# A change to a kernel

A Trainium2 kernel in raw Bass. Each change is traced through the code before it is run; then its result is given, and at the end why.

## The inputs

From the reference program:

~~~python
D_MODEL = 1024
BATCH = 1
SEQ = 1024
DEPTH = 2
N_EVEN = (DEPTH + 1) // 2
N_ODD = DEPTH // 2
DN_ALPHA = (2.0 * DEPTH) ** 0.25
DN_BETA = (8.0 * DEPTH) ** -0.25
RNN_WIDTH = D_MODEL // 2
RNN_HEADS = 8
RNN_HEAD_DIM = RNN_WIDTH // RNN_HEADS
CONV_WIDTH = 4
RG_C = 8.0
MLA_HEADS = 8
MLA_NOPE = 64
MLA_ROPE = 32
MLA_V = 64
MLA_Q_RANK = D_MODEL // 4
MLA_KV_RANK = D_MODEL // 8
MLA_WIDTH = MLA_HEADS * MLA_V
ROPE_THETA = 10000.0
Q_BLOCK = 128
AB_WIDTH = RNN_WIDTH + MLA_WIDTH
AB_IN = RNN_WIDTH + AB_WIDTH + MLA_Q_RANK + MLA_KV_RANK + MLA_ROPE
SSD_INNER = 2 * D_MODEL
SSD_HEAD_DIM = 64
SSD_HEADS = SSD_INNER // SSD_HEAD_DIM
SSD_GROUPS = 4
SSD_STATE = 128
SSD_CHUNK = 128
SSD_CONV_DIM = SSD_INNER + 2 * SSD_GROUPS * SSD_STATE
SSD_IN = SSD_INNER + SSD_CONV_DIM + SSD_HEADS
DEPTH_2 = 1
HEAD_DIM = 64
W_CONV = D_MODEL // 2
W_ATTN = D_MODEL - W_CONV
N_CONV_GROUPS = W_CONV // HEAD_DIM
N_ATTN_HEADS = W_ATTN // HEAD_DIM
CONV_K = 3
D_FF = 4 * D_MODEL
def setup_inputs(seed=0):
    out = dict(first_inputs(seed))
    for name, value in second_inputs(seed + 1).items():
        if name != "x":
            out[name + "_2"] = value
    return out
def setup_inputs(seed=0):
    import zlib
    import numpy as np
    out = dict(_drawn_inputs(seed))
    spreads = {}
    factors = {'ab_gate_a_b': 8.0,
     'ab_gate_x_b': 8.0,
     'mla_q_norm': 8.0,
     'mla_kv_norm': 8.0,
     'ssd_conv_b': 3.063,
     'g_ple_2': 39.678,
     'ab_conv_b': 2.729}
    for name, (base, spread) in spreads.items():
        noise = np.random.default_rng([zlib.crc32(name.encode()), seed]).standard_normal(out[name].shape)
        drawn = base * np.exp(spread * noise) if base else spread * noise
        out[name] = __import__('jax').numpy.asarray(drawn.astype(out[name].dtype))
    for name, factor in factors.items():
        out[name] = (out[name] * factor).astype(out[name].dtype)
    return out
~~~

## The kernel

This version passes the check below. Parts that the changes do not touch are left out, as marked.

~~~python
import concourse.bass as bass
from concourse import mybir
from contextlib import ExitStack
import numpy as np
F32 = mybir.dt.float32
F32R = mybir.dt.float32r
BF16 = mybir.dt.bfloat16
I32 = mybir.dt.int32
ALU = mybir.AluOpType
ACT = mybir.ActivationFunctionType
AX = mybir.AxisListType
P = 128
TOK = 1024
HB = 512
D = 1024
KT = D // P
# ... lines 17 to 22 left out
GROUPS, HPG, PDIM = 4, 8, 64
CHUNKS = TOK // P
SSD_HEADS = GROUPS * HPG
SB_SCALE = 64.0 ** -0.5
# ... lines 27 to 30 left out
N_SSD = 34
SSD_SLABS = 14
N_CORE = N_SSD + 7
N_IN2 = N_SSD + GROUPS * SSD_SLABS
# ... lines 35 to 46 left out
NVEC = _at
C_ID, C_AFTER, C_UPTO, C_ONES, C_BLK, C_NEGQ, C_NEGK, C_NOTLATER, C_NEGS = range(9)
# ... lines 49 to 55 stand in the diff
class Tally:
    def __init__(self, eng, sem, base=0):
        self.eng, self.sem, self.n, self.start = eng, sem, base, 0
    def __call__(self, ins):
        ins.then_inc(self.sem, 1)
        self.n = self.n + 1
    def wait(self):
        self.eng.wait_ge(self.sem, self.n)
    def loop(self, i, per):
        self.start, self.per = self.n, per
        self.n = i * per + self.start
    def end(self, times):
        self.n = self.start + self.per * times
def program(nc, x_t, pos, w, vec, rows, consts, p_t, out):
    ctx = ExitStack()
    with ctx:
        base = [(nc.sbuf_base + 127) // 128 * 128]
        def place(at, name, shape, dt):
            n = int(np.prod(shape[1:])) * (2 if dt == BF16 else 4)
            t = nc.alloc_sbuf_tensor_at(name, shape, dt, offset=at)
            return t, at + (n + 127) // 128 * 128
# ... lines 77 to 79 left out
        def sem(name):
            return ctx.enter_context(nc.semaphore(name))
        def region(specs):
            at, got = base[0], []
            for name, shape, dt in specs:
                t, at = place(at, name, shape, dt)
                got.append(t)
            assert at <= nc.sbuf_usable_end, (at, nc.sbuf_usable_end)
            return got, at
# ... lines 89 to 94 stand in the diff
        VC = sb("VC", [P, NVEC])
# ... lines 96 to 108 stand in the diff
            return pair(p).rearrange("p b t -> p (b t)")
        def col(name, j=0, n=1):
            return VC[:, VEC[name] + j:VEC[name] + j + n]
        (XCH, XCL, R, I_, A_, T_), _ = region([
# ... lines 113 to 115 left out
        (CQH, CQL, CKH, CKL, TRIG, K_, V_, MX, Q_), at = region([
            ("cq_hi", [P, 2, TOK], F32R), ("cq_lo", [P, 2, TOK], F32R), ("ckv_hi", [P, TOK], F32R),
            ("ckv_lo", [P, TOK], F32R), ("trig", [P, TOK], F32), ("mla_k", [P, 2, TOK], F32),
            ("mla_v", [P, 2, KT, P], F32), ("mla_mx", [P, 2, 8], F32), ("mla_q", [P, 2, TOK], F32)])
# ... lines 120 to 126 left out
        AN, _ = place(at, "angle", [P, 2, TOK], F32)
        (XR, TN, SQN, MU, RS), _ = region([
            ("x_again", [P, 2, TOK], F32), ("norm_t", [P, 2, TOK], F32), ("norm_sq", [P, 2, TOK], F32),
            ("norm_mu", [P, TOK], F32), ("norm_rs", [P, TOK], F32)])
        at = base[0]
        XS, at = place(at, "ssd_x", [P, 4, TOK], F32)
        YH, _ = place(base[0], "ssd_y_hi", [P, 4, TOK], F32R)
        YL, _ = place(at, "ssd_y_lo", [P, 4, TOK], F32R)
        Z, at = place(at, "ssd_z", [P, 4, TOK], F32)
        BT, at = place(at, "ssd_b", [P, TOK], F32)
        CT, at = place(at, "ssd_c", [P, TOK], F32)
        DTS, at = place(at, "ssd_dt", [P, 6, CHUNKS * SSD_HEADS], F32)
        AVH, _ = place(at, "ssd_a_upto_hi", [P, HPG, P], F32R)
        AV, at = place(at, "ssd_a_upto", [P, HPG, P], F32)
        E, at = place(at, "ssd_decay", [P, 2, HPG, P], F32)
        CV, _ = place(at, "ssd_conv", [P, 2, TOK], F32)
        XF, at = place(at, "ssd_xdt", [P, 2, HB], F32)
        XFD, at = place(at, "ssd_xdt_decayed", [P, 2, HB], F32)
        BK, at = place(at, "ssd_b_rows", [P, 2, P], F32)
        CB, at = place(at, "ssd_cb", [P, P], F32)
        ST, at = place(at, "ssd_state", [P, HB], F32)
        YR, at = place(at, "ssd_y_rows", [P, 2, HB], F32)
        AVL, at = place(at, "ssd_a_upto_lo", [P, HPG, P], F32R)
        AH, at = place(at, "ssd_a_hi", [P, CHUNKS * SSD_HEADS], F32R)
        AL, at = place(at, "ssd_a_lo", [P, CHUNKS * SSD_HEADS], F32R)
        assert at <= nc.sbuf_usable_end, at
# ... lines 153 to 168 stand in the diff
        PL, at = place(at, "ple_p_lo", [P, 2, TOK], F32R)
        assert at <= nc.sbuf_usable_end, at
# ... lines 171 to 176 left out
        s_w_hi = sem("w_hi_made")
        s_w_ready = sem("w_ready")
# ... lines 179 to 185 stand in the diff
        s_xhi = sem("x_hi_made")
        s_xlo = sem("x_split")
# ... lines 188 to 224 left out
        class Part:
            def __init__(self, sem, base):
                self.sem, self.base = sem, base
            def wait(self, eng, n):
                eng.wait_ge(self.sem, self.base + n)
        def norm_sems(center=False, bias=False, split=True, streamed=False):
# ... lines 231 to 235 left out
        ln2 = norm_sems(True, True, False)
        mix = norm_sems()
        mlp = norm_sems(streamed=True)
# ... lines 239 to 254 stand in the diff
        s_hv = sem("head_variance_steps")
        s_hr = sem("head_roots")
# ... lines 257 to 263 left out
        s_fe = sem("ffn_down_even_added")
# ... lines 265 to 323 left out
            def wait(self, eng, k):
                n = self.n0 + k
                eng.wait_ge(s_evac[n % 2], n // 2 + 1)
        class Down:
            def wait(self, eng, k):
                n = N_PLE - 4 + k // 2
                if k % 2 == 0:
                    eng.wait_ge(s_fe, 4 * FFN_BLOCKS - 4 + k // 2 + 2)
                else:
                    eng.wait_ge(s_evac[n % 2], n // 2 + 1)
        @block.tensor
        def _(pe):
            def product(outs, n, hi, lo, tiles=range(8), first=0, whole=None, ready=None):
                whole = whole or tiles
                slot = n % 2
                for k in tiles:
                    if ready is not None:
                        pe.wait_ge(ready[0], ready[1] + (k - first + 1))
                    for wt, acts in ((w_hi, (hi, lo)), (w_lo, (hi,))):
                        for a in acts:
                            for half in range(2):
                                mm = nc.tensor.matmul(
                                    outs[:, half, :], wt[:, slot, k, :], a[:, k - first, half * HB:(half + 1) * HB],
                                    start=(k == whole[0] and wt is w_hi and a is hi),
                                    stop=(k == whole[-1] and wt is w_lo))
                return mm
# ... lines 350 to 497 left out
            product(pair(N_DT % 2), N_DT, XH, XL, ready=(ln1["lo"].sem, ln1["lo"].base)).then_inc(s_slab, 1)
# ... lines 499 to 576 left out
            def out_slabs(n0, g):
                for q in range(4):
                    n = n0 + q
                    pe.wait_ge(s_w_ready, SSD_SLABS * g + (n + 1))
                    for e in range(2):
# ... lines 582 to 586 left out
                        mm = product(pair(2 + e), n, YH, YL, range(4 * e, 4 * e + 4), 4 * e,
                                     ready=(s_gl, 4 * g) if q == 0 and e == 0 else None)
# ... lines 589 to 614 left out
            def stream(n0, count, hi, lo, ready=None):
                for n in (n0, n0 + 1):
                    take(n)
                    product(pair(n % 2), n, hi, lo, ready=ready if n == n0 else None).then_inc(s_slab, 1)
                with pe.Fori(1, count // 2) as i:
                    for e in range(2):
                        n = n0 + e
# ... lines 622 to 687 stand in the diff
                    pe.wait_ge(s_hv, k - 1)
                for half in range(2):
                    mm = nc.tensor.matmul(PS[:, 4 + 2 * (k % 2) + half, :], CN[:, C_BLK, :], HQ[:, k % 2, half * HB:(half + 1) * HB],
# ... lines 691 to 694 left out
            def up(n0, dyn):
                for q in range(4):
                    n = n0 + q
                    pe.wait_ge(s_w_ready, 2 * dyn + (n + 1) if dyn is not None else n + 1)
                    pe.wait_ge(s_evac[n % 2], dyn + n // 2 if dyn is not None else n // 2)
                    product(pair(n % 2), n, XH, XL,
                            ready=(mlp["lo"].sem, mlp["lo"].base) if dyn is None and q == 0 else None).then_inc(s_slab, 1)
            def down(b, n0, turn, done):
                for q in range(4):
                    n = n0 + q
                    dyn = 0 if turn is None else 8 * turn
# ... lines 706 to 740 left out
            stream(N_PLE + 2, 8, XH, XL, (ple["lo"].sem, ple["lo"].base))
            norm_pe_streamed(fin)
        @block.scalar
        def _(act):
# ... lines 745 to 824 left out
            def exponentials(i, u, following):
                units = [(hf, j) for hf in range(2) for j in range(4 * (hf + 1))]
                for k, (hf, j) in enumerate(units):
                    q0 = max(0, j * P - hf * HB)
# ... lines 829 to 858 left out
            def norm_squares(s, k, streamed=True):
                if k >= 2:
                    s["ss"].wait(act, max(k - 2, 1) if streamed else k - 1)
                nc.scalar.activation(SQN[:, k % 2, :], H[:, k, :], ACT.Square).then_inc(s["sq"].sem, 1)
            def norm_root(s, eps, streamed=True):
# ... lines 864 to 867 left out
                    s["ss"].wait(act, KT)
                inverse_root(RS[:, :], flat(3), D, eps, s["v"].sem, s["v"].base, s["rs"].sem)
# ... lines 870 to 876 stand in the diff
                    else:
                        ready.wait(act, k + 1)
                    norm_squares(s, k, False)
                norm_root(s, EPS5 if bias else EPS6, False)
                for k in range(KT):
                    if not bias:
                        norm_hi(s, k)
# ... lines 884 to 889 stand in the diff
            norm_act(ln1, "ln1_b")
            act.wait_ge(s_slab, N_DT + 1)
            nc.scalar.activation(DTR[0:SSD_HEADS, :], flat(N_DT % 2)[0:SSD_HEADS, :], ACT.Copy).then_inc(s_evac[N_DT % 2], 1)
            act.wait_ge(s_dt, 1)
            e_, ab_ = AV[:, 0:2, :].rearrange("p a b -> p (a b)"), AV[:, 2:4, :].rearrange("p a b -> p (a b)")
            nc.scalar.activation(ab_, DTS[:, 0, :], ACT.Abs).then_inc(s_dta, 1)
            act.wait_ge(s_dta, 1)
            nc.scalar.activation(e_, ab_, ACT.Exp, scale=-1.0).then_inc(s_dta, 1)
            nc.scalar.activation(RW[:, 64:96], RW[:, 32:64], ACT.Exp).then_inc(s_dta, 1)
            nc.scalar.activation(AFTER_R[:, :], CN[:, C_AFTER, :], ACT.Copy).then_inc(s_dta, 1)
# ... lines 900 to 904 left out
            def silu_conv(n, q, g):
                act.wait_ge(s_evac[n % 2], (SSD_SLABS // 2) * g + n // 2 + 1)
                dst = BT[:, :] if q == 0 else CT[:, :] if q == 1 else XS[:, q - 2, :]
# ... lines 908 to 936 left out
            def after(g):
# ... lines 938 to 942 left out
                for m in range(4):
                    act.wait_ge(s_gt, 4 * g + (m + 1))
                    nc.scalar.activation(YH[:, m, :], CV[:, m % 2, :], ACT.Copy).then_inc(s_gh, 1)
# ... lines 946 to 953 left out
                silu_z(N_CORE + 13, 0, 0, g)
# ... lines 955 to 999 stand in the diff
                    if k >= 2:
                        act.wait_ge(s_hs, k - 1)
                    nc.scalar.activation(HQ[:, k % 2, :], src, ACT.Square).then_inc(s_hq, 1)
# ... lines 1003 to 1022 left out
            def up(b, n0, turn):
                dyn, cnt = (0, 4 * b) if turn is None else (16 * turn, 8 * turn + 4 * b)
# ... lines 1025 to 1076 left out
        def _(dve):
# ... lines 1078 to 1261 left out
                    v.tensor_tensor(XL[:, k, :], src, XH_f[:, k, :], ALU.subtract).then_inc(s["lo"].sem, 1)
# ... lines 1263 to 1366 left out
            def conv_tile(n, q, g, cg):
# ... lines 1368 to 1374 left out
                for d in (1, 2, 3):
                    ins = v.scalar_tensor_tensor(out=y[:, d:TOK], in0=src[:, 0:TOK - d], scalar=wcol(3 - d),
# ... lines 1377 to 1382 left out
            def out_tiles(n0, g, centre=None):
                for q in range(4):
# ... lines 1385 to 1389 left out
                    if centre:
                        done = (SSD_SLABS // 2) * g + n // 2 + 1
# ... lines 1392 to 1414 left out
            for tally in (a_t, b_t, c_t, cv):
                tally.end(GROUPS - 1)
            group(GROUPS - 1)
            centre2 = Tally(dve, ln2["c"].sem, ln2["c"].base)
            out_tiles(N_CORE + 3, GROUPS - 1, centre2)
# ... lines 1420 to 1489 stand in the diff
                    if k >= 2:
                        dve.wait_ge(s_hl, k - 1)
                    src = CONV[:, k, :] if k < 4 else ATT[:, k - 4, :]
                    v.scalar_tensor_tensor(out=HT[:, k % 2, :], in0=src, scalar=col("g_co", k), in1=HR[:, k % 2, :],
                                           op0=ALU.mult, op1=ALU.mult).then_inc(s_ht, 1)
                if k:
                    dve.wait_ge(s_hh, k)
                    v.tensor_tensor(XL[:, k - 1, :], HT[:, (k - 1) % 2, :], XH_f[:, k - 1, :], ALU.subtract).then_inc(s_hl, 1)
# ... lines 1498 to 1504 stand in the diff
            norm_dve(mlp, "g_mlp")
            def up_tile(b, q, n, half, cnt):
                dve.wait_ge(s_evac[n % 2], half + n // 2 + 1)
                v.tensor_tensor(FT[:, q % 2, :], FT[:, q % 2, :], FT[:, q % 2, :], ALU.mult).then_inc(s_ff, 1)
                dve.wait_ge(s_fh, cnt + q + 1)
                v.tensor_tensor(UL[:, b % 2, q, :], FT[:, q % 2, :], UH[:, b % 2, q, :].bitcast(F32), ALU.subtract).then_inc(s_fl, 1)
            def down_tiles(n, dyn, done, q):
                dve.wait_ge(s_fo, 4 * done + (q + 1))
                v.tensor_tensor(H[:, 2 * q, :], H[:, 2 * q, :], flat(2), ALU.add).then_inc(s_fe, 1)
                dve.wait_ge(s_slab, 2 * dyn + (n + 1))
                v.tensor_tensor(H[:, 2 * q + 1, :], H[:, 2 * q + 1, :], flat(3), ALU.add).then_inc(s_evac[n % 2], 1)
# ... lines 1516 to 1550 left out
def _layout(inputs):
# ... lines 1552 to 1554 left out
    def slabs(wm, kt):
        K, M = wm.shape
        per = 8 // kt
        a = wm.reshape(K // P // kt, kt, P, M // P // per, per, P)
        return a.transpose(0, 3, 2, 4, 1, 5).reshape(-1, P, 1024)
# ... lines 1560 to 1598 left out
    for g in range(GROUPS):
        out.append(part["z", g])
        if g < GROUPS - 1:
            out += [part["b", g + 1], part["c", g + 1], part["out", g], part["x", g + 1], part["z0", g + 1]]
# ... lines 1603 to 1614 stand in the diff
        if b < FFN_BLOCKS:
            out.append(slabs(up[:, 512 * b:512 * b + 512], 8))
        if b:
            out.append(slabs(down[512 * (b - 1):512 * b], 4))
# ... lines 1619 to 1675 left out
~~~

## The check

Each version is built for the chip and then run in the instruction-level simulator with its race detector on. The run must end, and the outputs must be finite and agree with the reference within bounds. A version can fail by a data race, a semaphore race, a deadlock, NaN or inf, wrong values, a read of memory that it has not written, or a refusal by the build. The simulator fills memory that was never written with NaN and refuses most reads of bytes that still belong to an earlier tile.

## Change 1, to the kernel above

~~~diff
--- before.py
+++ after.py
@@ -49,7 +49,24 @@
 NCONST = 9
 SB_UNITS = [(hf, j) for hf in range(2) for j in range(4 * hf + 3, -1, -1)]
 NU = len(SB_UNITS)
-N_SB = N_IN2 + 12
+SB_ORDER = [("v", 0), ("q", 0), ("k", 0), ("cc", 0), ("cu", 0), ("v", 1), ("q", 1), ("k", 1),
+            ("cb", 0), ("cc", 1), ("v", 2), ("q", 2), ("k", 2), ("cu", 1), ("cb", 1), ("cc", 2),
+            ("v", 3), ("q", 3), ("k", 3), ("cu", 2), ("cb", 2), ("cc", 3), ("cu", 3), ("cb", 3)]
+SB_AT = {key: N_IN2 + _i for _i, key in enumerate(SB_ORDER)}
+SB_BANK_USE = [key for key in SB_ORDER if key[0] != "k"]
+SB_FILL = [
+    [(2, 1), (2, 0), (3, 0), (2, 0), (2, 0), (2, 0), (2, 1), (2, 1), (2, 1), (1, 2), (2, 1), (3, 0), (2, 2), (2, 2)],
+    [(2, 1), (2, 0), (3, 0), (2, 0), (2, 0), (2, 0), (2, 1), (2, 1), (2, 1), (1, 2), (2, 1), (3, 0), (2, 2), (2, 2)],
+    [(2, 1), (2, 1), (2, 1), (3, 0), (2, 1), (1, 2), (2, 1), (3, 1), (3, 1), (3, 1), (3, 1), (3, 0), (2, 2), (2, 2)],
+    [(2, 1), (2, 1), (2, 1), (3, 0), (2, 0), (2, 1), (3, 0), (2, 1), (1, 2), (3, 1), (2, 1), (3, 0), (2, 1), (1, 0)]]
+SB_STEPS = NU + 2
+SB_WIDE = [max(0, j * P - hf * HB) for hf, j in SB_UNITS]
+def sb_finished(m, step, place):
+    done = 24 + sum(a + b for mm in range(m) for a, b in SB_FILL[mm]) + sum(a + b for a, b in SB_FILL[m][:step])
+    done += SB_FILL[m][step][0] if place else 0
+    return [SB_ORDER[n] for n in range(done // 8, (done + SB_FILL[m][step][place]) // 8)]
+def sb_bank_turn(key):
+    return SB_BANK_USE.index(key)
 DT_STEPS = 23
 TWO_PI_PARTS = (6.28125, 0.0019350051879882812, 3.019916050561733e-07)
 MAX_STEPS = {5: (0, 1), 6: (2, 3), 7: (4,), 8: (5,), 9: (6,), 10: (7,)}
@@ -89,6 +106,7 @@
         w_stage = sb("w_stage", [P, 2, 8, P])
         w_hi = sb("w_hi", [P, 2, 8, P], F32R)
         w_lo = sb("w_lo", [P, 2, 8, P], F32R)
+        h_at = base[0]
         H = sb("H", [P, KT, TOK])
         XH = sb("XH", [P, KT, TOK], F32R)
         XL = sb("XL", [P, KT, TOK], F32R)
@@ -96,13 +114,16 @@
         CN = sb("CN", [P, NCONST, P])
         RW = sb("RW", [P, 96])
         ident_b = sb("ident_b", [P, P], BF16)
+        negq_at = base[0]
         negq_b = sb("negq_b", [P, P], BF16)
         negk_b = sb("negk_b", [P, P], BF16)
         SM = sb("SM", [P, 10, 8])
+        after_at = base[0]
         AFTER_R = sb("after_r", [P, P], F32R)
         EPS5, EPS6 = SM[:, 0, 6:7], SM[:, 0, 7:8]
         XH_f, XL_f = XH[:, :, :].bitcast(F32), XL[:, :, :].bitcast(F32)
         PS = ctx.enter_context(nc.psum_tensor("PS", [P, 8, HB], F32))
+        h_kept = nc.dram_tensor("h_kept", (KT, P, TOK), F32, kind="Internal").ap()
         def pair(p):
             return PS[:, 2 * p:2 * p + 2, :]
         def flat(p):
@@ -153,16 +174,32 @@
         SUM2 = YR[:, :, :].rearrange("p a b -> p (a b)")
         DTR = E[:, 1, :, :].rearrange("p h l -> p (h l)")
         DT, ADT, DS, ECS, DEC = (DTS[:, q, :].rearrange("p (c h) -> p c h", h=SSD_HEADS) for q in range(5))
-        (CONV, ATT, QH, KH, VT, VH, SB_L, SB_P, SB_A), at = region([
-            ("conv_out", [P, 4, TOK], F32), ("attn_out", [P, 4, TOK], F32), ("sb_q", [P, TOK], F32), ("sb_k", [P, TOK], F32),
-            ("sb_v_t", [P, TOK], F32), ("sb_v", [P, KT, P], F32), ("sb_log", [P, 2, 2, HB], F32),
-            ("sb_softplus", [P, 3, 2, HB], F32), ("sb_a", [P, 3, 2, HB], F32)])
-        at = base[0] + 48 * 1024
+        CONV, at = place(h_at, "conv_out", [P, 4, TOK], F32)
+        ATT, at = place(at, "attn_out", [P, 4, TOK], F32)
+        assert at == h_at + KT * TOK * 4
+        ZS, at = place(base[0], "sb_z", [P, 3, 2, HB], F32)
+        WL, _ = place(base[0], "sb_weight_lo", [P, 3, 2, HB], F32R)
+        SPL, _ = place(at, "sb_softplus_lo", [P, 3, 2, HB], F32R)
+        SPF, at = place(at, "sb_softplus", [P, 3, 2, HB], F32)
+        SPH, at = place(at, "sb_softplus_hi", [P, 3, 2, HB], F32R)
+        WH, at = place(at, "sb_weight_hi", [P, 2, 2, HB], F32R)
+        QHI, at = place(at, "sb_q_hi", [P, TOK], F32R)
+        QLO, at = place(at, "sb_q_lo", [P, TOK], F32R)
+        KHI, at = place(at, "sb_k_hi", [P, TOK], F32R)
+        KLO, at = place(at, "sb_k_lo", [P, TOK], F32R)
+        VHL, at = place(at, "sb_v_hi_lo", [P, KT, 2, P], F32R)
+        VT, at = place(at, "sb_v_t", [P, TOK], F32)
+        CC, at = place(at, "conv_gated", [P, TOK], F32)
+        OS, at = place(at, "sb_out_low_part", [P, HB], F32)
+        REST_R, at = place(at, "rest_r", [P, P], F32R)
+        assert at <= nc.sbuf_usable_end, at
+        H2, _ = place(base[0] + 32 * 1024, "h_again", [P, KT, TOK], F32)
+        FROM_R, _ = place(after_at, "from_r", [P, P], F32R)
+        negs_b, _ = place(negq_at, "negs_b", [P, P], BF16)
+        at = base[0]
         HQ, at = place(at, "head_sq", [P, 2, TOK], F32)
         HR, at = place(at, "head_rs", [P, 2, TOK], F32)
         HT, at = place(at, "head_t", [P, 2, TOK], F32)
-        CC = SB_P[:, 0, :, :].rearrange("p a b -> p (a b)")
-        CU = SB_P[:, 1, :, :].rearrange("p a b -> p (a b)")
         (FT, UH, UL), _ = region([("ffn_t", [P, 2, TOK], F32), ("ffn_u_hi", [P, 2, 4, TOK], F32R), ("ffn_u_lo", [P, 2, 4, TOK], F32R)])
         PJ, at = place(base[0] + 32 * 1024, "ple_proj", [P, KT, TOK], F32)
         PH, at = place(at, "ple_p_hi", [P, 2, TOK], F32R)
@@ -179,7 +216,6 @@
         s_slab = sem("slab_done")
         s_evac = [sem("evac_even"), sem("evac_odd")]
         s_st_out = [sem("out_stored_even"), sem("out_stored_odd")]
-        s_dg = sem("sb_diagonal_steps")
         block = ctx.enter_context(nc.Block())
         s_x = [sem(f"x_loaded{j}") for j in range(4)]
         s_setup = sem("setup_dve")
@@ -239,16 +275,29 @@
         ple = norm_sems(streamed=True)
         fin = norm_sems(split=False, streamed=True)
         s_cc = sem("conv2_steps")
+        s_hk = sem("h_kept")
+        s_h2 = sem("h_again_loaded")
+        s_mask = sem("sb_masks_made")
+        s_bank = sem("sb_slab_bank_freed")
         s_vt = sem("sb_v_turned")
-        s_vc = sem("sb_v_copied")
+        s_vh = sem("sb_v_hi_made")
+        s_vl = sem("sb_v_split")
+        s_qh = sem("sb_q_hi_made")
+        s_kh = sem("sb_k_hi_made")
+        s_kl = sem("sb_k_split")
         s_z = sem("sb_scores")
+        s_zc = sem("sb_scores_copied")
         s_al = sem("sb_log_steps")
         s_sp = sem("sb_softplus_made")
-        s_ls = sem("sb_log_sigmoid_made")
+        s_sph = sem("sb_softplus_hi_made")
+        s_spl = sem("sb_softplus_split")
         s_su = sem("sb_suffix_sums")
         s_d = sem("sb_log_weights")
         s_w = sem("sb_weights")
+        s_wh = sem("sb_weights_hi_made")
+        s_wl = sem("sb_weights_split")
         s_o = sem("sb_value_products")
+        s_os = sem("sb_output_low_parts")
         s_at = sem("sb_output_copied")
         s_hq = sem("head_squares")
         s_hs = sem("head_square_sums")
@@ -622,66 +671,100 @@
                         pe.wait_ge(s_w_ready, 2 * i + (n + 1))
                         pe.wait_ge(s_evac[n % 2], i + n // 2)
                         product(pair(n % 2), n, hi, lo).then_inc(s_slab, 1)
-            stream(N_IN2, 12, XH, XL, (mix["lo"].sem, mix["lo"].base))
-            with pe.Fori(0, 2) as i:
-                for mm_ in range(2):
-                    def at(per, k):
-                        return (2 * per) * i + (per * mm_ + k)
-                    for q in range(3):
-                        n = N_SB + 3 * mm_ + q
-                        pe.wait_ge(s_w_ready, 6 * i + (n + 1))
-                        pe.wait_ge(s_evac[n % 2], 3 * i + n // 2)
-                        pe.wait_ge(s_at, at(4, 1))
-                        product(pair(n % 2), n, XH, XL).then_inc(s_slab, 1)
-                    for q in range(3):
-                        n = N_SB + 3 * mm_ + q
-                        pe.wait_ge(s_evac[n % 2], 3 * i + n // 2 + 1)
-                    for t in range(KT):
-                        mm = nc.tensor.transpose(PS[:, 6 + t // 4, (t % 4) * P:(t % 4 + 1) * P], VT[:, t * P:(t + 1) * P], CN[:, C_ID, :])
-                    mm.then_inc(s_vt, 1)
-                    pe.wait_ge(s_vc, at(1, 1))
-                    for step in range(-2, NU + 1):
-                        t = step
-                        if 0 <= t < NU:
-                            hf, j = SB_UNITS[t]
-                            q0, first = max(0, j * P - hf * HB), j == 4 * hf + 3
-                            pe.wait_ge(s_sp, at(NU, t + 1))
-                            if first and hf == 1:
-                                pe.wait_ge(s_d, at(NU, 4))
-                            for u in range(2):
-                                mm = nc.tensor.matmul(PS[:, 2 + u, q0:HB], CN[:, C_AFTER, :], SB_P[:, t % 3, u, q0:HB],
-                                                      start=first, stop=True, skip_group_check=True)
-                            mm.then_inc(s_su, 1)
-                        t = step + 2
-                        if t < NU:
-                            hf, j = SB_UNITS[t]
-                            q0 = max(0, j * P - hf * HB)
-                            if t >= 2:
-                                pe.wait_ge(s_ls, at(NU, t - 1))
-                            for u in range(2):
-                                o = slice(64 * u, 64 * u + 64)
-                                mm = nc.tensor.matmul(pair(3 * (t % 2))[:, u, q0:HB], KH[o, j * P:(j + 1) * P],
-                                                      QH[o, hf * HB + q0:(hf + 1) * HB], start=True, stop=True)
-                            mm.then_inc(s_z, 1)
-                        t = step - 1
-                        if t >= 0:
-                            hf, j = SB_UNITS[t]
-                            q0, first = max(0, j * P - hf * HB), j == 4 * hf + 3
-                            pe.wait_ge(s_w, at(NU, t + 1))
-                            if first and hf == 1:
-                                pe.wait_ge(s_at, at(4, 3))
-                            for u in range(2):
-                                mm = nc.tensor.matmul(PS[0:64, 4 + u, q0:HB], VH[:, j, 64 * u:64 * u + 64], SB_A[:, t % 3, u, q0:HB],
-                                                      start=first, stop=True, skip_group_check=True)
-                            mm.then_inc(s_o, 1)
-                        t = step
-                        if 0 <= t < NU and SB_UNITS[t][1] > 0:
-                            hf, j = SB_UNITS[t]
-                            q0 = max(0, j * P - hf * HB)
-                            pe.wait_ge(s_d, at(NU, t + 1))
-                            for u in range(2):
-                                nc.tensor.matmul(PS[:, 2 + u, q0:HB], CN[:, C_UPTO, :], SB_P[:, t % 3, u, q0:HB],
-                                                 start=False, stop=True, skip_group_check=True)
+            sb_outs = {"v": pair(3), "k": pair(0), "q": pair(3), "cc": pair(3), "cu": pair(3), "cb": pair(3)}
+            progress = [0]
+            def sb_pieces(count):
+                for _ in range(count):
+                    i, k = divmod(progress[0], 8)
+                    kind, m = SB_ORDER[i]
+                    n = N_IN2 + i
+                    outs = pair(2) if (kind, m) == ("q", 0) else sb_outs[kind]
+                    if k == 0:
+                        pe.wait_ge(s_w_ready, n + 1)
+                        if kind == "k":
+                            if m:
+                                pe.wait_ge(s_zc, NU * m)
+                        elif i > 1:
+                            pe.wait_ge(s_bank, sb_bank_turn((kind, m)))
+                    mm = product(outs, n, XH, XL, [k], 0, range(8), ready=(mix["lo"].sem, mix["lo"].base) if i == 0 else None)
+                    if k == 7:
+                        mm.then_inc(s_slab, 1)
+                    progress[0] += 1
+            def turn_v(m):
+                pe.wait_ge(s_bank, sb_bank_turn(("v", m)) + 1)
+                pe.wait_ge(s_d, NU * m) if m else None
+                for t in range(KT):
+                    mm = nc.tensor.transpose(PS[:, 2 + t // 4, (t % 4) * P:(t % 4 + 1) * P], VT[:, t * P:(t + 1) * P], CN[:, C_ID, :])
+                mm.then_inc(s_vt, 1)
+            def sb_scores(m, t):
+                (hf, j), q0, T = SB_UNITS[t], SB_WIDE[t], NU * m + t
+                if t == 0:
+                    pe.wait_ge(s_kl, m + 1)
+                pe.wait_ge(s_zc, T) if T else None
+                for kk, qq in ((KHI, QHI), (KLO, QHI), (KHI, QLO)):
+                    for u in range(2):
+                        o = slice(64 * u, 64 * u + 64)
+                        mm = nc.tensor.matmul(PS[:, u, q0:HB], kk[o, j * P:(j + 1) * P], qq[o, hf * HB + q0:(hf + 1) * HB],
+                                              start=(kk is KHI and qq is QHI), stop=(qq is QLO and j < 4 * hf), skip_group_check=True)
+                if j >= 4 * hf:
+                    for u in range(2):
+                        mm = nc.tensor.matmul(PS[:, u, q0:q0 + P], ident_b[:, :], negs_b[:, :], start=False, stop=True, skip_group_check=True)
+                mm.then_inc(s_z, 1)
+            def sb_suffix(m, t):
+                (hf, j), q0, T = SB_UNITS[t], SB_WIDE[t], NU * m + t
+                first = j == 4 * hf + 3
+                pe.wait_ge(s_spl, T + 1)
+                if t == 0:
+                    pe.wait_ge(s_vl, m + 1)
+                elif first:
+                    pe.wait_ge(s_d, T)
+                for src in (SPH, SPL):
+                    for u in range(2):
+                        mm = nc.tensor.matmul(PS[:, 2 + u, q0:HB], FROM_R[:, :], src[:, T % 3, u, q0:HB],
+                                              start=(first and src is SPH), stop=True, skip_group_check=True)
+                mm.then_inc(s_su, 1)
+            def sb_carry(m, t):
+                (hf, j), q0, T = SB_UNITS[t], SB_WIDE[t], NU * m + t
+                if j == 0:
+                    return
+                pe.wait_ge(s_d, T + 1)
+                for src in (SPH, SPL):
+                    for u in range(2):
+                        nc.tensor.matmul(PS[:, 2 + u, q0:HB], REST_R[:, :], src[:, T % 3, u, q0:HB],
+                                         start=False, stop=True, skip_group_check=True)
+            def sb_values(m, t):
+                (hf, j), q0, T = SB_UNITS[t], SB_WIDE[t], NU * m + t
+                first = j == 4 * hf + 3
+                pe.wait_ge(s_wl, T + 1)
+                if first:
+                    pe.wait_ge(s_at, 4 * m + 2 * hf) if m or hf else None
+                for src, slot in ((WH, T % 2), (WL, T % 3)):
+                    for u in range(2):
+                        mm = nc.tensor.matmul(PS[:, 4 + u, q0:HB], VHL[:, j, u, :], src[:, slot, u, q0:HB],
+                                              start=(first and src is WH), stop=True, skip_group_check=True)
+                mm.then_inc(s_o, 1)
+            sb_pieces(24)
+            turn_v(0)
+            pe.wait_ge(s_mask, 3)
+            for m in range(4):
+                for step in range(SB_STEPS):
+                    early, late = SB_FILL[m][step]
+                    if step == 0:
+                        sb_pieces(early)
+                    if step < NU:
+                        sb_scores(m, step)
+                    if step:
+                        sb_pieces(early)
+                    if 1 <= step <= NU:
+                        sb_suffix(m, step - 1)
+                    if step >= 2:
+                        sb_values(m, step - 2)
+                    if step == NU + 1 and m < 3:
+                        turn_v(m + 1)
+                    sb_pieces(late)
+                    if 1 <= step <= NU:
+                        sb_carry(m, step - 1)
+            assert progress[0] == 8 * len(SB_ORDER)
             for k in range(8):
                 pe.wait_ge(s_hq, k + 1)
                 if k >= 2:
@@ -870,7 +953,7 @@
             def norm_hi(s, k):
                 s["t"].wait(act, k + 1)
                 nc.scalar.activation(XH[:, k, :], TN[:, k % 2, :], ACT.Copy).then_inc(s["hi"].sem, 1)
-            def norm_act(s, bias=None, split=True, ready=None):
+            def norm_act(s, bias=None, split=True, ready=None, keep=False):
                 for k in range(KT):
                     if bias:
                         s["c"].wait(act, k + 9)
@@ -884,6 +967,11 @@
                         continue
                     s["t"].wait(act, k + 1)
                     nc.scalar.activation(H[:, k, :], TN[:, k % 2, :], ACT.Identity, bias=col(bias, k)).then_inc(s["h"].sem, 1)
+                    if keep:
+                        for k_ in (k - 1, k)[k == 0:1 + (k == KT - 1)]:
+                            if k_ >= 0:
+                                s["h"].wait(act, k_ + 1)
+                                act.dma_start(h_kept[k_, :, :], H[:, k_, :]).then_inc(s_hk, 16)
                     if split:
                         s["h"].wait(act, k + 1)
                         nc.scalar.activation(XH[:, k, :], H[:, k, :], ACT.Copy).then_inc(s["hi"].sem, 1)
@@ -955,45 +1043,73 @@
             core(GROUPS - 1)
             after(GROUPS - 1)
             ln2["c"].wait(act, 8)
-            norm_act(ln2, "ln2_b", False)
+            norm_act(ln2, "ln2_b", False, keep=True)
             norm_act(mix, None, True, ln2["h"])
-            def copy_slab(n, dst, dyn=0, half=0, scale=1.0):
-                act.wait_ge(s_slab, dyn + (n + 1))
-                nc.scalar.activation(dst, flat(n % 2), ACT.Copy, scale=scale).then_inc(s_evac[n % 2], 1)
+            nc.scalar.activation(REST_R[:, :], CN[:, C_NOTLATER, :], ACT.Copy).then_inc(s_mask, 1)
+            def sb_copies(key):
+                kind, m = key
+                act.wait_ge(s_slab, SB_AT[key] + 1)
+                if kind == "v":
+                    nc.scalar.activation(VT[:, :], flat(3), ACT.Copy).then_inc(s_bank, 1)
+                elif kind == "q":
+                    nc.scalar.activation(QHI[:, :], flat(3 if m else 2), ACT.Copy, scale=SB_SCALE).then_inc(s_qh, 1)
+                elif kind == "k":
+                    nc.scalar.activation(KHI[:, :], flat(0), ACT.Copy).then_inc(s_kh, 1)
+                elif kind == "cc":
+                    if m:
+                        act.wait_ge(s_cc, 4 * m - 1)
+                    nc.scalar.activation(CC[:, :], flat(3), ACT.Copy).then_inc(s_bank, 1)
+            def v_hi(m):
+                act.wait_ge(s_vt, m + 1)
+                nc.scalar.activation(VHL[:, :, :, 0:64].rearrange("p t u d -> p (t u) d"),
+                                     PS[:, 2:4, :].rearrange("p b (x d) -> p (b x) d", d=64), ACT.Copy).then_inc(s_vh, 1)
+            def low_parts(m, hf):
+                act.wait_ge(s_o, NU * m + (4 if hf == 0 else NU))
+                if m or hf:
+                    act.wait_ge(s_at, 4 * m + 2 * hf)
+                nc.scalar.activation(OS[64:128, :], PS[64:128, 4, :], ACT.Copy).then_inc(s_os, 1)
+                nc.scalar.activation(OS[0:64, :], PS[64:128, 5, :], ACT.Copy).then_inc(s_os, 1)
+            for key in SB_ORDER[:3]:
+                sb_copies(key)
+            v_hi(0)
+            nc.scalar.preload_act_table_set("natural_log_exp_and_others")
             for m in range(4):
-                if m:
-                    act.wait_ge(s_cc, 4 * m - 3)
-                copy_slab(N_IN2 + 3 * m, CC)
-            with act.Fori(0, 2) as i:
-                for mm_ in range(2):
-                    def at(per, k):
-                        return (2 * per) * i + (per * mm_ + k)
-                    for q, dst in enumerate((QH, KH, VT)):
-                        copy_slab(N_SB + 3 * mm_ + q, dst[:, :], 6 * i, 3 * i, SB_SCALE if q == 0 else 1.0)
-                    act.wait_ge(s_vt, at(1, 1))
-                    nc.scalar.activation(VH[:, :, :].rearrange("p t d -> p (t d)"), flat(3), ACT.Copy).then_inc(s_vc, 1)
-                    nc.scalar.preload_act_table_set("natural_log_exp_and_others")
-                    for step in range(-2, NU):
-                        t = step
-                        if t >= 0:
-                            hf, j = SB_UNITS[t]
-                            q0 = max(0, j * P - hf * HB)
-                            act.wait_ge(s_d, at(NU, t + 1))
-                            nc.scalar.activation(SB_A[:, t % 3, :, q0:HB], SB_A[:, t % 3, :, q0:HB], ACT.Exp).then_inc(s_w, 1)
-                        t = step + 2
-                        if t < NU:
-                            hf, j = SB_UNITS[t]
-                            q0 = max(0, j * P - hf * HB)
-                            z, l = pair(3 * (t % 2))[:, :, q0:HB], SB_L[:, t % 2, :, q0:HB]
-                            act.wait_ge(s_z, at(NU, t + 1))
-                            if t >= 2:
-                                act.wait_ge(s_sp, at(NU, t - 1))
-                            nc.scalar.activation(l, z, ACT.Abs).then_inc(s_al, 1)
-                            act.wait_ge(s_al, at(3 * NU, 3 * t + 1))
-                            nc.scalar.activation(l, l, ACT.Exp, scale=-1.0).then_inc(s_al, 1)
-                            act.wait_ge(s_al, at(3 * NU, 3 * t + 2))
-                            nc.scalar.activation(l, l, ACT.Ln, bias=1.0).then_inc(s_al, 1)
-            act.wait_ge(s_at, 17)
+                for step in range(SB_STEPS):
+                    if step < NU:
+                        q0, T = SB_WIDE[step], NU * m + step
+                        z, l = ZS[:, T % 3, :, q0:HB], SPF[:, T % 3, :, q0:HB]
+                        act.wait_ge(s_zc, T + 1)
+                        nc.scalar.activation(l, z, ACT.Abs).then_inc(s_al, 1)
+                    for key in sb_finished(m, step, 0):
+                        sb_copies(key)
+                    if step < NU:
+                        act.wait_ge(s_al, 3 * T + 1)
+                        nc.scalar.activation(l, l, ACT.Exp, scale=-1.0).then_inc(s_al, 1)
+                        act.wait_ge(s_al, 3 * T + 2)
+                        nc.scalar.activation(l, l, ACT.Ln, bias=1.0).then_inc(s_al, 1)
+                    if 1 <= step <= NU:
+                        q1, T1 = SB_WIDE[step - 1], NU * m + step - 1
+                        a = ZS[:, T1 % 3, :, q1:HB]
+                        act.wait_ge(s_d, T1 + 1)
+                        nc.scalar.activation(a, a, ACT.Exp).then_inc(s_w, 1)
+                    if step < NU:
+                        act.wait_ge(s_sp, T + 1)
+                        nc.scalar.activation(SPH[:, T % 3, :, q0:HB], l, ACT.Copy).then_inc(s_sph, 1)
+                    if 1 <= step <= NU:
+                        act.wait_ge(s_w, T1 + 1)
+                        if T1 >= 2:
+                            act.wait_ge(s_o, T1 - 1)
+                        nc.scalar.activation(WH[:, T1 % 2, :, q1:HB], a, ACT.Copy).then_inc(s_wh, 1)
+                    if step in (5, NU + 1):
+                        low_parts(m, int(step > 5))
+                    if step == NU + 1 and m < 3:
+                        v_hi(m + 1)
+                    for key in sb_finished(m, step, 1):
+                        sb_copies(key)
+            act.wait_ge(s_at, 16)
+            act.wait_ge(s_bank, len(SB_BANK_USE))
+            for k in range(0, KT, 2):
+                act.dma_start(H2[:, k:k + 2, :], h_kept[k:k + 2, :, :].rearrange("k p t -> p k t")).then_inc(s_h2, 16)
             for k in range(9):
                 if k < 8:
                     src = CONV[:, k, :] if k < 4 else ATT[:, k - 4, :]
@@ -1420,70 +1536,87 @@
             norm_dve(ln2, "ln2_g", center=centre2, split=False, keep=True)
             norm_dve(mix, "g_mix")
             cc = Tally(dve, s_cc)
+            v.tensor_scalar(FROM_R[:, :], CN[:, C_NOTLATER, :], -1.0, 1.0, ALU.mult, ALU.add).then_inc(s_mask, 1)
+            v.tensor_copy(negs_b[:, :], CN[:, C_NEGS, :]).then_inc(s_mask, 1)
+            def sb_lows(key):
+                kind, m = key
+                if kind == "q":
+                    dve.wait_ge(s_qh, m + 1)
+                    v.scalar_tensor_tensor(out=QLO[:, :], in0=flat(3 if m else 2), scalar=SB_SCALE, in1=QHI[:, :].bitcast(F32),
+                                           op0=ALU.mult, op1=ALU.subtract).then_inc(s_bank, 1)
+                elif kind == "k":
+                    dve.wait_ge(s_kh, m + 1)
+                    v.tensor_tensor(KLO[:, :], flat(0), KHI[:, :].bitcast(F32), ALU.subtract).then_inc(s_kl, 1)
+                elif kind == "cu":
+                    y = CONV[:, m, :]
+                    dve.wait_ge(s_slab, SB_AT[key] + 1)
+                    dve.wait_ge(s_bank, sb_bank_turn(key))
+                    v.tensor_tensor(CC[:, :], flat(3), CC[:, :], ALU.mult).then_inc(s_bank, 1)
+                    if m == 0:
+                        dve.wait_ge(s_hk, 16 * KT)
+                    dve.wait_ge(s_bank, sb_bank_turn(key) + 1)
+                    cc(v.tensor_scalar(y, CC[:, :], col("c2_w", 8 + m), None, ALU.mult)); cc.wait()
+                    for d in (1, 2):
+                        cc(v.scalar_tensor_tensor(out=y[:, d:TOK], in0=CC[:, 0:TOK - d], scalar=col("c2_w", 4 * (2 - d) + m),
+                                                  in1=y[:, d:TOK], op0=ALU.mult, op1=ALU.add)); cc.wait()
+                elif kind == "cb":
+                    y = CONV[:, m, :]
+                    dve.wait_ge(s_slab, SB_AT[key] + 1)
+                    v.tensor_tensor(y, flat(3), y, ALU.mult).then_inc(s_bank, 1)
+                    cc(v.memset(SM[:, 3, 0:1], 0.0))
+            def v_lo(m):
+                dve.wait_ge(s_vh, m + 1)
+                v.tensor_tensor(VHL[:, :, :, 64:128].rearrange("p t u d -> p (t u) d"),
+                                PS[:, 2:4, :].rearrange("p b (x d) -> p (b x) d", d=64),
+                                VHL[:, :, :, 0:64].bitcast(F32).rearrange("p t u d -> p (t u) d"), ALU.subtract).then_inc(s_vl, 1)
+            def add_parts(m, hf):
+                dve.wait_ge(s_os, 4 * m + 2 * hf + 2)
+                if m == 0 and hf == 0:
+                    dve.wait_ge(s_hk, 16 * KT)
+                for u in range(2):
+                    low = OS[64:128, :] if u == 0 else OS[0:64, :]
+                    v.tensor_tensor(ATT[64 * u:64 * u + 64, m, hf * HB:(hf + 1) * HB], PS[0:64, 4 + u, :], low, ALU.add).then_inc(s_at, 1)
+            def weights_lo(m, t):
+                q0, T = SB_WIDE[t], NU * m + t
+                dve.wait_ge(s_wh, T + 1)
+                v.tensor_tensor(WL[:, T % 3, :, q0:HB], ZS[:, T % 3, :, q0:HB], WH[:, T % 2, :, q0:HB].bitcast(F32),
+                                ALU.subtract).then_inc(s_wl, 1)
+            v.memset(SM[:, 5, 0:1], 0.0).then_inc(s_fe, 1)
+            sb_lows(("q", 0))
+            sb_lows(("k", 0))
+            v_lo(0)
             for m in range(4):
-                n = N_IN2 + 3 * m
-                y = CONV[:, m, :]
-                dve.wait_ge(s_evac[n % 2], n // 2 + 1)
-                dve.wait_ge(s_slab, n + 2)
-                cc(v.tensor_tensor(CU, flat((n + 1) % 2), CC, ALU.mult)); cc.wait()
-                v.tensor_scalar(y, CU, col("c2_w", 8 + m), None, ALU.mult).then_inc(s_evac[(n + 1) % 2], 1)
-                dve.wait_ge(s_evac[(n + 1) % 2], (n + 1) // 2 + 1)
-                for d in (1, 2):
-                    cc(v.scalar_tensor_tensor(out=y[:, d:TOK], in0=CU[:, 0:TOK - d], scalar=col("c2_w", 4 * (2 - d) + m),
-                                              in1=y[:, d:TOK], op0=ALU.mult, op1=ALU.add)); cc.wait()
-                dve.wait_ge(s_slab, n + 3)
-                v.tensor_tensor(y, flat(n % 2), y, ALU.mult).then_inc(s_evac[n % 2], 1)
-                dve.wait_ge(s_evac[n % 2], n // 2 + 2)
-                cc(v.memset(SM[:, 3, 0:1], 0.0))
-            dg = Tally(dve, s_dg)
-            v.memset(SM[:, 4, 0:1], 0.0).then_inc(s_at, 1)
-            v.memset(SM[:, 5, 0:1], 0.0).then_inc(s_fe, 1)
-            with dve.Fori(0, 2) as i:
-                dg.loop(i, 32)
-                for mm_ in range(2):
-                    def at(per, k):
-                        return (2 * per) * i + (per * mm_ + k)
-                    def over_heads(c):
-                        return CN[:, c, :].unsqueeze(1).to_broadcast([P, 2, P])
-                    def copy_out(t):
-                        hf = SB_UNITS[t][0]
-                        dve.wait_ge(s_o, at(NU, t + 1))
-                        for u in range(2):
-                            a = ATT[64 * u:64 * u + 64, bass.ds(2 * i + mm_, 1), hf * HB:(hf + 1) * HB].rearrange("p o t -> p (o t)")
-                            v.tensor_copy(a, PS[0:64, 4 + u, :]).then_inc(s_at, 1)
-                    for step in range(-1, NU):
-                        t = step
-                        if t >= 0:
-                            hf, j = SB_UNITS[t]
-                            q0 = max(0, j * P - hf * HB)
-                            ls = SB_A[:, t % 3, :, q0:HB]
-                            dve.wait_ge(s_su, at(NU, t + 1))
-                            v.tensor_tensor(ls, ls, PS[:, 2:4, q0:HB], ALU.subtract).then_inc(s_d, 1)
-                        if t >= 1 and SB_UNITS[t - 1][1] == 0:
-                            copy_out(t - 1)
-                        t = step + 1
-                        if t < NU:
-                            hf, j = SB_UNITS[t]
-                            q0 = max(0, j * P - hf * HB)
-                            z, l = pair(3 * (t % 2))[:, :, q0:HB], SB_L[:, t % 2, :, q0:HB]
-                            sp, ls = SB_P[:, t % 3, :, :], SB_A[:, t % 3, :, :]
-                            dve.wait_ge(s_al, at(3 * NU, 3 * t + 3))
-                            if t >= 3:
-                                dve.wait_ge(s_o, at(NU, t - 2))
-                            ins = v.scalar_tensor_tensor(out=sp[:, :, q0:HB], in0=z, scalar=0.0, in1=l, op0=ALU.max, op1=ALU.add)
-                            if j >= 4 * hf:
-                                dg(ins); dg.wait()
-                                v.tensor_tensor(ls[:, :, q0:HB], z, sp[:, :, q0:HB], ALU.subtract).then_inc(s_ls, 1)
-                                dve.wait_ge(s_ls, at(NU, t + 1))
-                                v.tensor_tensor(sp[:, :, q0:q0 + P], sp[:, :, q0:q0 + P], over_heads(C_NOTLATER), ALU.mult).then_inc(s_sp, 1)
-                                dg(v.tensor_tensor(ls[:, :, q0:q0 + P], ls[:, :, q0:q0 + P], over_heads(C_NEGS), ALU.add)); dg.wait()
-                            else:
-                                ins.then_inc(s_sp, 1)
-                                dve.wait_ge(s_sp, at(NU, t + 1))
-                                v.tensor_tensor(ls[:, :, q0:HB], z, sp[:, :, q0:HB], ALU.subtract).then_inc(s_ls, 1)
-                                dve.wait_ge(s_ls, at(NU, t + 1))
-                    copy_out(NU - 1)
-            dg.end(2)
+                for step in range(SB_STEPS):
+                    if step < NU:
+                        q0, T = SB_WIDE[step], NU * m + step
+                        z = ZS[:, T % 3, :, q0:HB]
+                        dve.wait_ge(s_z, T + 1)
+                        if T >= 3:
+                            dve.wait_ge(s_o, T - 2)
+                        v.tensor_copy(z, PS[:, 0:2, q0:HB]).then_inc(s_zc, 1)
+                    if step >= 2:
+                        weights_lo(m, step - 2)
+                    for key in sb_finished(m, step, 0):
+                        sb_lows(key)
+                    if 1 <= step <= NU:
+                        q1, T1 = SB_WIDE[step - 1], NU * m + step - 1
+                        d_ = ZS[:, T1 % 3, :, q1:HB]
+                        dve.wait_ge(s_su, T1 + 1)
+                        v.tensor_tensor(d_, d_, PS[:, 2:4, q1:HB], ALU.subtract).then_inc(s_d, 1)
+                    if step < NU:
+                        sp = SPF[:, T % 3, :, q0:HB]
+                        dve.wait_ge(s_al, 3 * T + 3)
+                        v.scalar_tensor_tensor(out=sp, in0=z, scalar=0.0, in1=sp, op0=ALU.max, op1=ALU.add).then_inc(s_sp, 1)
+                        dve.wait_ge(s_sph, T + 1)
+                        v.tensor_tensor(SPL[:, T % 3, :, q0:HB], sp, SPH[:, T % 3, :, q0:HB].bitcast(F32), ALU.subtract).then_inc(s_spl, 1)
+                    if step in (5, NU + 1):
+                        add_parts(m, int(step > 5))
+                    if step == NU + 1 and m < 3:
+                        v_lo(m + 1)
+                    for key in sb_finished(m, step, 1):
+                        sb_lows(key)
+            for e in range(2):
+                v.memset(SM[:, 4 + 4 * e, 0:1], 0.0).then_inc(s_evac[e], 12)
             for k in range(9):
                 if k < 8:
                     dve.wait_ge(s_hr, k + 1)
@@ -1498,7 +1631,9 @@
             for k in range(KT):
                 n = N_OUT2 + k
                 dve.wait_ge(s_slab, n + 1)
-                v.tensor_tensor(H[:, k, :], H[:, k, :], flat(n % 2), ALU.add).then_inc(s_evac[n % 2], 1)
+                if k == 0:
+                    dve.wait_ge(s_h2, 16 * KT // 2)
+                v.tensor_tensor(H[:, k, :], H2[:, k, :], flat(n % 2), ALU.add).then_inc(s_evac[n % 2], 1)
                 if k:
                     add_squares(mlp, k - 1)
             add_squares(mlp, KT - 1)
@@ -1603,12 +1738,10 @@
         else:
             out.append(part["out", g])
     w2 = f["w_in_2"][0]
-    for m in range(4):
-        for o in (512, 1024, 0):
-            out.append(slabs(w2[:, o + 128 * m:o + 128 * m + 128], 8))
-    for m in range(4):
-        for o in (1536, 2048, 2560):
-            out.append(slabs(w2[:, o + 128 * m:o + 128 * m + 128], 8))
+    first = {"cb": 0, "cc": 512, "cu": 1024, "q": 1536, "k": 2048, "v": 2560}
+    for kind, m in SB_ORDER:
+        o = first[kind] + 128 * m
+        out.append(slabs(w2[:, o:o + 128], 8))
     out.append(slabs(f["w_out_2"][0], 8))
     up, down = f["w_up_2"][0], f["w_down_2"][0]
     for b in range(FFN_BLOCKS + 1):
~~~

### Trace

1. The diff, in order.
 - Constants: SB_ORDER (24 slabs), SB_FILL, turn helpers; N_SB goes.
 - Buffers: CONV and ATT over H; ZS/WL and SPF/SPL alias; H2 at +32 KiB; FROM_R over AFTER_R; negs_b over negq_b; HQ/HR/HT at +0; DRAM h_kept.
 - Semaphores: s_bank, s_zc, s_hk, s_h2, s_mask and others.
 - PE: slab pieces interleaved with scores, suffixes, values; banks 0-1 scores and k, 2-3 suffix and V transpose, 4-5 values and q0, 6-7 other slabs.
 - ACT: H saved to DRAM, copies, softplus, hi parts, low_parts, reload into H2.
 - DVE: lows, conv, add_parts, two memsets adding 12 to s_evac, H from H2.
 - Layout: slabs emitted in SB_ORDER.

2. Piece counts. Each row sums a+b: m=0 gives 3,2,3,2,2,2,3,3,3,3,3,3,4,4 = 40; m=1 40; m=2 48; m=3 40. 24+168 = 192 = 8*24, so the progress assert holds. The slabs complete at the ends of m=0..3 are 8, 13, 19, 24, and each of the first three ends with "k" m+1.

3. Does the next q overwrite QHI while scores still read it? For m=0, q1 ends at local piece 32: step 11's early three (29 to 32), after sb_scores(0,11). For m=2, q3 ends at 40, again step 11 early. Its s_slab increment follows the scores' matmuls, and the Trainium skill's TensorE page says matmuls complete in program order. KHI is later still: k1 ends in step 13 late.

4. Bank 0-1 sharing. k1 begins in step 12 with `pe.wait_ge(s_zc, NU * m)` = 12, so score 11 has been copied. `sb_scores(1,0)` waits s_kl>=2, after KLO read flat(0); KHI preceded it through s_kh. No overlap.

5. Can another increment satisfy an s_bank wait? Turns: v0 0, q0 1, cc0 2, cu0 3, v1 4, q1 5, cb0 6. From cc0 on, each slab waits for all earlier frees, so increments are serial. The exception is v0/q0: turn_v(0) waits for 1, and q0 frees on DVE. But QLO waits s_qh, which ACT raises on QHI, after the VT copy in ACT's strict FIFO. VT's increment is first. In cu, `sb_bank_turn(key) + 1` can only be its own multiply, since the next slab has not started.

6. Does PE block on a slab start whose predecessor is freed only after later PE work? Step 9 of m=0 is (1,2): v1 ends early, q1 starts late and needs v1's copy, in ACT step 9 place 0, after Abs only. Step 6 (2,1) ends cu0 early; DVE frees it at place 0, after weights_lo(4), whose chain needs suffix 4 from PE step 5. m=2 boundaries at steps 2, 5, 7, 9 and m=3 at 2, 5, 8, 10 have this form. At step 0 early pieces precede scores, but for m=1 cb0 needs turn 6, and q1 was freed in step 11. No cycle.

7. Ring slots. ZS T%3: DVE waits s_o>=T-2, so values T-3 are complete. SPF/SPH T%3: ACT's Abs waits s_zc T+1, behind that same s_o; carry T-3 is issued in PE step T-2 before values T-3 in step T-1. WH T%2: ACT waits s_o>=T1-1, values T1-2. In-place chains on one engine go through the other: z to s_zc to s_al; sp to s_sp to s_sph; exp to s_w to s_wh. Each read has a wait.

8. Suffix banks. suffix(t=0) waits s_vl; t=4 waits s_d T; others follow carry's s_d wait. start=True only on the first clears the bits of the bank, so newly reached columns overwrite, per the Trainium skill's PSUM page. turn_v(m+1) waits s_d for all of m and sits after values 11, so VHL is rewritten after its readers. VHL rows: t*2+u matches PS index b*8+x.

9. Output. Values give hi-V rows 0-63, lo-V rows 64-127. low_parts at step 5 needs s_o 12m+4, met by values(3) in PE step 5; add_parts waits s_os 4m+2hf+2; PE's next first values wait s_at 4m+2hf. ACT and DVE do not read bank 4/5 together. One PSUM and one SBUF input is legal.

10. Masking arithmetic. negs are added to z, so masked softplus is 0 and weight 0. z minus an inclusive suffix equals the old (z-sp) minus exclusive. That needs 1-NOTLATER to include the diagonal, i.e. a strict NOTLATER. The constants' construction is left out; a separate C_UPTO beside C_NOTLATER indicates strictness. FROM+REST is all ones in any case.

11. CONV/ATT over H. The slice (k-1,k)[k==0:1+(k==7)] yields none at k=0, then 0..5, then 6,7: eight DMAs, 128. Both first writers wait `16 * KT`, the full total. DVE's own mix reads precede them; ACT's squares precede the root.

12. H2 spans 32-64 KiB, over SPH's tail, WH, Q, K and part of VHL. ACT waits s_at>=16, behind the last values, hence all PE reads; the DRAM writes are covered since DVE waited s_hk before its first s_at. Four loads give 64, the value awaited. HQ/HR/HT fill 0-24 KiB; norm buffers end at 32 KiB. H writes follow the output slab, which needed all XH tiles from CONV/ATT.

13. s_evac. N_IN2 = 34+56 = 90, so each parity stood at 45; 24 slabs formerly added 12 each. The memsets give 57 = 114//2, what the next slab needs. Banks 0-3 were drained by DVE already; ACT waits s_bank 20 for 6-7. The new region ends near 78.5 KiB, below the former 80.

14. Conv: cc(m) waits s_cc 4m-1: three steps of cu plus one of cb per m, in list order. Masks: s_mask reaches 3 from one ACT and two DVE writes, awaited before scores. FROM_R and negs_b land on constants whose SSD and MLA use is over. Column offsets in the layout match the old ones per kind.

15. No fault was found. The riskiest new access is writing CONV/ATT over H, closed by `dve.wait_ge(s_hk, 16 * KT)`, with the reload closed by `act.wait_ge(s_at, 16)`. Residual doubt is the unseen masks and the 12-step increments. The forecast is a pass.

Verdict before the run: it passes the check (chance of passing: 80 in 100).

### Result

The version passed the check. It also gave the right result on a Trainium2 chip.

## Why change 1 passed

A near version deadlocked:

~~~text
DeadlockException: Deadlock detected!
simulate(): machine quiescent with 64 timeline(s) still parked — deadlock:
  core 0 I-10844: parked on SemWait { wait: SyncWait { sync_type: semaphore, id: 109, ant_name: Some("slab_done"), wait_mode: sem_ge_imm, wait_value: Some(91), wait_reg: None }, receive_overhead_ns: 8 }
  core 0 I-13951: parked on SemWait { wait: SyncWait { sync_type: semaphore, id: 173, ant_name: Some("sb_q_hi_made"), wait_mode: sem_ge_imm, wait_value: Some(1), wait_reg: None }, receive_overhead_ns: 7 }
[cut]
~~~

From that version to this one:

~~~diff
--- before.py
+++ after.py
@@ -687,5 +687,5 @@
                         elif i > 1:
                             pe.wait_ge(s_bank, sb_bank_turn((kind, m)))
-                    mm = product(outs, n, XH, XL, [k], 0, range(8), ready=(mix["lo"].sem, mix["lo"].base + k) if i == 0 else None)
+                    mm = product(outs, n, XH, XL, [k], 0, range(8), ready=(mix["lo"].sem, mix["lo"].base) if i == 0 else None)
                     if k == 7:
                         mm.then_inc(s_slab, 1)
~~~

The easiest place to break is slab 0, `("v", 0)`, which starts while the `mix` norm is still filling `XL`. `product` already counts per tile with `pe.wait_ge(ready[0], ready[1] + (k - first + 1))`. The new `sb_pieces` calls it with one tile, `[k]`, and `first` 0, so `(mix["lo"].sem, mix["lo"].base)` gives base+1 to base+8 for k = 0 to 7. The norm raises `s["lo"].sem` once per tile, eight times, and each wait matches the tile about to be read.

The near version passed `mix["lo"].base + k`, so k was added twice. Its waits were base+1, 3, 5, 7, then base+9 at k = 4, above the eight increments. PE likely stops there; its own timeline is not in the printed part.

The two printed waits follow from that. `N_IN2` is 34 + 56 = 90, so the ACT copy of slab 0 waits for `slab_done` 91, which only slab 0's k = 7 piece supplies. ACT is thereby kept from `QHI`, so the DVE wait on `sb_q_hi_made` 1 in `sb_lows(("q", 0))` is never met.

The deciding rule comes from the code: a threshold must not exceed what its producer can signal before the waiter proceeds.

The trace in hindsight. The forecast was right. One sentence of step 7 is false: the in-place chains do not all go through the other engine. ACT waits on its own `s_al` between `Abs`, `Exp` and `Ln`, and on its own `s_w` before the copy into `WH`. The conclusion that each read has a wait still holds. Steps 2 to 9 and 11 to 13 close the bank, ring-slot, `H` overlay and `s_evac` risks; the sums recount to 40, 40, 48, 40 pieces, 57 on each parity and 78.5 KiB.

The trace never tested the `ready` threshold of slab 0, the place where the near version deadlocked. Step 2 counted pieces but not the value each piece waits for.

Step 10 rested on a guess about left-out constants ("indicates strictness"), and step 14 on unseen lines for the end of the old mask uses. The passing run settles both doubts for this input.

To carry over. When a change cuts a multi-tile product into one-tile calls, compute the wait threshold inside the helper for the first, middle and last tile, and compare the last with the total number of increments the producer makes.
